# A change to a kernel

A Trainium2 kernel in Tile. Each change is traced through the code before it is run; then its result is given, and at the end why.

## The inputs

From the reference program:

~~~python
D_MODEL = 1024
BATCH = 1
SEQ = 512
DEPTH = 1
CHUNK = 64
EPS = 1e-6
POOL_WINDOWS = (2, 4, 8, 16)
POOL_WIDTH = D_MODEL
POOL_GROUP = POOL_WIDTH // len(POOL_WINDOWS)
LRU_WIDTH = D_MODEL
LRU_BLOCKS = 16
LRU_BLOCK = LRU_WIDTH // LRU_BLOCKS
CONV_WIDTH = 4
LRU_C = 8.0
SB_HEADS = 8
SB_HEAD_DIM = 128
SB_WIDTH = SB_HEADS * SB_HEAD_DIM
Q_BLOCK = 128
N_BRANCH = 3
IN_COLS = POOL_WIDTH + LRU_WIDTH + 3 * SB_WIDTH + N_BRANCH * D_MODEL
D_FF = ((8 * D_MODEL + 3 * 256 - 1) // (3 * 256)) * 256
kernel_name = "hybrid_pool_rglru_stickbreak_block"
_drawn_inputs = setup_inputs
def setup_inputs(seed: int = 0) -> dict:
    key = jax.random.key(seed)
    ks = jax.random.split(key, 24)
    f32 = jnp.float32
    nrm = lambda k, shape, s: jax.random.normal(k, shape, f32) * s
    u = jax.random.uniform(ks[13], (DEPTH, LRU_WIDTH), f32, minval=0.9, maxval=0.999)
    p = u ** (1.0 / LRU_C)
    lru_lambda = jnp.log(p) - jnp.log1p(-p)
    return {
        "x": nrm(ks[0], (BATCH, SEQ, D_MODEL), 1.0),
        "norm_mix": 1.0 + nrm(ks[1], (DEPTH, D_MODEL), 0.02),
        "w_in": nrm(ks[2], (DEPTH, D_MODEL, IN_COLS), D_MODEL ** -0.5),
        "b_gate": nrm(ks[3], (DEPTH, N_BRANCH * D_MODEL), 0.01),
        "w_pool": nrm(ks[4], (DEPTH, len(POOL_WINDOWS), POOL_GROUP, POOL_GROUP), POOL_GROUP ** -0.5),
        "pool_scale": 1.0 + nrm(ks[5], (DEPTH, POOL_WIDTH), 0.1),
        "conv_w": nrm(ks[6], (DEPTH, CONV_WIDTH, LRU_WIDTH), CONV_WIDTH ** -0.5),
        "conv_b": nrm(ks[7], (DEPTH, LRU_WIDTH), 0.01),
        "w_rg": nrm(ks[8], (DEPTH, LRU_BLOCKS, LRU_BLOCK, LRU_BLOCK), LRU_BLOCK ** -0.5),
        "b_rg": nrm(ks[9], (DEPTH, LRU_WIDTH), 0.01),
        "w_ig": nrm(ks[10], (DEPTH, LRU_BLOCKS, LRU_BLOCK, LRU_BLOCK), LRU_BLOCK ** -0.5),
        "b_ig": nrm(ks[11], (DEPTH, LRU_WIDTH), 0.01),
        "lru_lambda": lru_lambda,
        "q_norm": 1.0 + nrm(ks[14], (DEPTH, SB_HEAD_DIM), 0.02),
        "k_norm": 1.0 + nrm(ks[15], (DEPTH, SB_HEAD_DIM), 0.02),
        "w_branch": nrm(ks[16], (DEPTH, N_BRANCH, D_MODEL, D_MODEL), D_MODEL ** -0.5),
        "w_out": nrm(ks[17], (DEPTH, D_MODEL, D_MODEL), D_MODEL ** -0.5),
        "norm_ffn": 1.0 + nrm(ks[18], (DEPTH, D_MODEL), 0.02),
        "w_ffn_gate": nrm(ks[19], (DEPTH, D_MODEL, D_FF), D_MODEL ** -0.5),
        "w_ffn_up": nrm(ks[20], (DEPTH, D_MODEL, D_FF), D_MODEL ** -0.5),
        "w_ffn_down": nrm(ks[21], (DEPTH, D_FF, D_MODEL), D_FF ** -0.5),
    }
def setup_inputs(seed=0):
    import zlib
    import numpy as np
    out = dict(_drawn_inputs(seed))
    spreads = {}
    factors = {'norm_mix': 3.849,
     'b_gate': 8.0,
     'b_rg': 56.405,
     'b_ig': 48.043,
     'q_norm': 8.0,
     'k_norm': 8.0,
     'norm_ffn': 4.571,
     'conv_b': 6.204}
    for name, (base, spread) in spreads.items():
        noise = np.random.default_rng([zlib.crc32(name.encode()), seed]).standard_normal(out[name].shape)
        drawn = base * np.exp(spread * noise) if base else spread * noise
        out[name] = __import__('jax').numpy.asarray(drawn.astype(out[name].dtype))
    for name, factor in factors.items():
        out[name] = (out[name] * factor).astype(out[name].dtype)
    return out
~~~

## The kernel

This version passes the check below. Lines that stand in the diff are not repeated here, as marked.

~~~python
from contextlib import ExitStack
import concourse.bass as bass
import concourse.tile as tile
from concourse import mybir
from concourse.masks import make_identity
from concourse._compat import with_exitstack
F32 = mybir.dt.float32
F32R = mybir.dt.float32r
BF16 = mybir.dt.bfloat16
AF = mybir.ActivationFunctionType
ALU = mybir.AluOpType
AX = mybir.AxisListType
PSUM = bass.MemoryType.PSUM
P = 128
S = 512
D = 1024
KT = D // P
NS = S // P
DFF = 2816
NF = DFF // P
EPS = 1e-6
HD = 128
QSCALE = float(HD) ** -0.5
NEG = -1.0e30
VEC_SIZES = [
    ("norm_mix", 8), ("b_gate", 24), ("pool_scale", 8), ("conv_w", 32), ("conv_b", 8),
    ("b_rg", 8), ("b_ig", 8), ("lru_lambda", 8), ("q_norm", 1), ("k_norm", 1), ("norm_ffn", 8),
]
VOFF = {}
_o = 0
for _n, _s in VEC_SIZES:
# ... lines 32 to 39 stand in the diff
def layer_kernel(ctx: ExitStack, tc: tile.TileContext, x, xt, vecs, w_in, w_pool, w_rg, w_ig,
                 w_branch, w_out, w_fg, w_fu, w_fd, out):
    nc = tc.nc
    act = nc.scalar.activation
    dve = nc.vector
    cst = ctx.enter_context(tc.tile_pool(name="cst", bufs=1))
    wp = ctx.enter_context(tc.tile_pool(name="wp", bufs=3))
    mp = ctx.enter_context(tc.tile_pool(name="mp", bufs=8))
    specs = []
    def cols(ap, k0, nk, c0, nc_):
        return ap[k0 * P:(k0 + nk) * P, c0:c0 + nc_].rearrange("(k p) c -> p k c", p=P)
    def add_chunk256(key, ap, c0):
        specs.append((key + (0,), cols(ap, 0, 4, c0, 256), 4, 256))
# ... lines 53 to 59 stand in the diff
        add_chunk256(("br", br, c), w_branch[br], c * 256)
    def add_pool(g):
        add_chunk256(("pool", g), w_in, g * 256)
    def add_lru(c):
        add_chunk256(("lru", c), w_in, 1024 + c * 256)
    add_pool(0)
    add_pool(1)
    add_gate(0, 0)
    add_pool(2)
    add_gate(0, 1)
    add_pool(3)
    add_gate(0, 2)
    add_lru(0)
    add_branch(0, 0)
    add_gate(0, 3)
    for c in range(1, 4):
# ... lines 76 to 92 stand in the diff
    for c in range(4):
        add_chunk256(("out", c), w_out, c * 256)
    for c in range(NF // 2):
        add_chunk256(("fg", c), w_fg, c * 256)
        add_chunk256(("fu", c), w_fu, c * 256)
    for e in range(2):
        for k in range(NF // 2):
            specs.append((("fd", e, k), cols(w_fd, 2 * k, 2, e * 512, 512), 2, 512))
    ready = {}
    state = {"i": 0}
    def load_split(src, shape, name, hl_alloc, dma_only=False):
        raw = wp.tile(shape, F32, tag="raw", name="raw" + name)
        nc.sync.dma_start(raw, src)
        hi, lo = hl_alloc(name)
        def split():
            act(hi, raw, AF.Copy)
            dve.tensor_tensor(lo, raw, hi.bitcast(F32), ALU.subtract)
        if dma_only:
            return hi, lo, split
        split()
        return hi, lo
    def emit_next():
        i = state["i"]
        if i >= len(specs):
            return
        key, src, a, b = specs[i]
        state["i"] = i + 1
        if i == 0:
            hi = wp.tile([P, a, b], F32R, tag="whi", name="whi0")
            lo = wp.tile([P, a, b], F32R, tag="wlo", name="wlo0")
            raw = wp.tile([P, a, b], F32, tag="raw", name="raw0")
            state["first"] = lambda c: (
                nc.sync.dma_start(raw[:, c, :], src[:, c, :]),
                act(hi[:, c, :], raw[:, c, :], AF.Copy),
                dve.tensor_tensor(lo[:, c, :], raw[:, c, :], hi[:, c, :].bitcast(F32), ALU.subtract))
            ready[key] = hi, lo
            return
        ready[key] = load_split(src, [P, a, b], str(i), lambda n: (
            wp.tile([P, a, b], F32R, tag="whi", name="whi" + n),
            wp.tile([P, a, b], F32R, tag="wlo", name="wlo" + n)))
    def weights(*key):
        while key not in ready:
            emit_next()
        while len(ready) < 3 and state["i"] < len(specs):
            emit_next()
        return ready.pop(key)
    def mm3(ps, lh, ll, rh, rl, start, stop):
        nc.tensor.matmul(ps, lh, rh, start=start, stop=False)
        nc.tensor.matmul(ps, lh, rl, start=False, stop=False)
        nc.tensor.matmul(ps, ll, rh, start=False, stop=stop)
    vt = cst.tile([P, NV], F32, tag="vt", name="vt")
    nc.sync.dma_start(vt, vecs)
    def vcol(name, i=0):
        o = VOFF[name] + i
        return vt[:, o:o + 1]
    idn = cst.tile([P, P], F32, tag="idn", name="idn")
    make_identity(nc, idn)
    ones = cst.tile([P, P], F32, tag="ones", name="ones")
    nc.gpsimd.memset(ones, 1.0)
    def use_log_exp():
        if state.get("act") != "log_exp":
            tc.keep_in_program_order(nc.scalar.preload_act_table_set("natural_log_exp_and_others"))
            state["act"] = "log_exp"
    def rsqrt(y, ms, n, sfx):
        t = cst.tile([P, n], F32, tag="rsq" + sfx, name="rsq" + sfx)
        use_log_exp()
        act(t, ms, AF.Ln)
        act(t, t, AF.Exp, scale=-0.5)
        dve.tensor_tensor(y, t, t, ALU.mult)
        dve.tensor_tensor(y, y, ms, ALU.mult)
# ... lines 163 to 170 stand in the diff
        return slot(name, F32R)
    def split_hl(src, nm):
        h = slot_r(nm + "h")
        l = slot_r(nm + "l")
        act(h, src, AF.Copy)
        dve.tensor_tensor(l, src, h.bitcast(F32), ALU.subtract)
        return h, l
    bg = []
    def tick(n=1):
        for _ in range(n):
            if bg:
                bg.pop(0)()
    def chan_chunk(key, rhs, nticks=0, pool=pmm):
        pss = [pool.tile([P, S], F32, tag="mm", name="ps_" + "_".join(map(str, key)) + f"_{j}")
               for j in range(2)]
        for half in range(2):
            wh, wl = weights(*key, half)
            for j in range(2):
                for kk in range(4):
                    k = 4 * half + kk
                    cs = slice(j * P, (j + 1) * P)
                    mm3(pss[j], wh[:, kk, cs], wl[:, kk, cs], rhs[k][0], rhs[k][1],
                        k == 0, k == KT - 1)
                tick(nticks)
        return pss
    def merge(br, c, pss, gts):
        for j in range(2):
            if br == 0:
                m = mp.tile([P, S], F32, tag="m", name=f"m{c}{j}")
                dve.tensor_tensor(m, pss[j], gts[j], ALU.mult)
                merged.append(m)
            else:
                m = merged[2 * c + j]
                dve.tensor_tensor(gts[j], pss[j], gts[j], ALU.mult)
# ... lines 205 to 217 stand in the diff
        ht = []
        def make_h(k):
            hh = slot_r(f"hh{k}")
            hl = slot_r(f"hl{k}")
            gcol = vcol("norm_mix", k)
            act(hh, xts[k], AF.Copy, scale=gcol)
            dve.scalar_tensor_tensor(hl, xts[k], gcol, hh.bitcast(F32), ALU.mult, ALU.subtract)
            ht.append((hh, hl))
        emit_next()
        for k in range(4):
            if k % 2 == 0:
                state["first"](slice(k, k + 2))
            load_xt(k)
            make_h(k)
        emit_next()
        for k in range(4, KT):
            load_xt(k)
            make_h(k)
        emit_next()
        idb = cst.tile([P, P], BF16, tag="idb", name="idb")
        make_identity(nc, idb)
        mask = cst.tile([P, P], BF16, tag="mask", name="mask")
        nc.gpsimd.memset(mask, 0.0)
        nc.gpsimd.affine_select(out=mask, in_=mask, compare_op=ALU.is_gt, fill=NEG, base=0,
                                pattern=[[-1, P]], channel_multiplier=1)
        invpos = cst.tile([P, 16], F32, tag="invpos", name="invpos")
        for i in range(16):
            nc.gpsimd.memset(invpos[:, i:i + 1], 1.0 / (i + 1))
        wth = [ap1.tile([P, w], F32R, tag=f"wth{i}", name=f"wth{i}") for i, w in enumerate(WTW)]
        wtl = [ap1.tile([P, w], F32R, tag=f"wtl{i}", name=f"wtl{i}") for i, w in enumerate(WTW)]
        nc.gpsimd.memset(wth[2][:, 0:P].bitcast(F32), 0.0)
        nc.gpsimd.memset(wtl[2][:, 0:P].bitcast(F32), 0.0)
        rx16 = cst.tile([P, 16], F32, tag="rx16", name="rx16")
        rx2 = cst.tile([P, 16], F32, tag="rx2", name="rx2")
        rx = cst.tile([P, NS], F32, tag="rx", name="rx")
        rb = ap1.tile([P, S], F32, tag="rb", name="rb")
        def input_rms():
            ssq = cst.tile([P, NS, 2], F32, tag="ssqa", name="ssqa")
            ms = cst.tile([P, NS], F32, tag="msa", name="msa")
            for n, t in enumerate(staging("xs")):
                sj, ej = divmod(n, 2)
                nc.sync.dma_start(t, x[sj * P:(sj + 1) * P, ej * 512:(ej + 1) * 512])
                act(t, t, AF.Square, accum_out=ssq[:, sj, ej:ej + 1])
            dve.tensor_tensor(ms, ssq[:, :, 0], ssq[:, :, 1], ALU.add)
            dve.tensor_scalar(ms, ms, 1.0 / D, EPS, ALU.mult, ALU.add)
            rsqrt(rx, ms, NS, "a")
            bg[0:0] = [lambda: None, rms_broadcast]
        def rms_broadcast():
            ps = paux.tile([P, S], F32, tag="aux", name="rbps")
            for s in range(NS):
                dg = slot(f"dg{s}")
# ... lines 269 to 277 stand in the diff
        dve.tensor_scalar(qg, vcol("q_norm"), QSCALE, None, ALU.mult)
        lam = vt[:, VOFF["lru_lambda"]:VOFF["lru_lambda"] + 8]
        lt = [cst.tile([P, 8], F32, tag=f"lt{i}", name=f"lt{i}") for i in range(5)]
        nlam, eb, ex, s2, acc = lt
        dve.tensor_scalar(nlam, lam, -1.0, None, ALU.mult)
        dve.tensor_tensor(ex, nlam, lam, ALU.min)
        nc.gpsimd.memset(eb, 2.718281828459045)
        nc.gpsimd.tensor_tensor(ex, eb, ex, ALU.pow)
        dve.tensor_scalar(s2, ex, 2.0, None, ALU.add)
        dve.reciprocal(s2, s2)
        dve.tensor_tensor(ex, ex, s2, ALU.mult)
        dve.tensor_tensor(s2, ex, ex, ALU.mult)
        dve.tensor_scalar(acc, s2, 1.0 / 17, 1.0 / 15, ALU.mult, ALU.add)
        for n in (13, 11, 9, 7, 5, 3, 1):
            dve.tensor_tensor(acc, acc, s2, ALU.mult)
            dve.tensor_scalar(acc, acc, 1.0 / n, None, ALU.add)
        dve.tensor_tensor(acc, acc, ex, ALU.mult)
        dve.tensor_scalar(nlam, nlam, 0.0, 0.5, ALU.max, ALU.mult)
        dve.tensor_tensor(acc, acc, nlam, ALU.add)
        cpos = cst.tile([P, 8], F32, tag="cpos", name="cpos")
# ... lines 298 to 317 stand in the diff
        pool_w = {}
# ... lines 319 to 326 stand in the diff
        def evac_u(ps, name):
            u = slot(name)
            act(u, ps, AF.Copy)
            return u
        def pool_mean(g, j, u):
            w = 2 << g
            dve.tensor_tensor(u, u, rb, ALU.mult)
            prev, sh = u, 1
            while sh < w:
                nxt = slot(f"pw{g}{j}{sh}")
                dve.tensor_copy(nxt[:, 0:sh], prev[:, 0:sh])
                dve.tensor_tensor(nxt[:, sh:], prev[:, sh:], prev[:, 0:S - sh], ALU.add)
                prev = nxt
                sh *= 2
            dve.scalar_tensor_tensor(prev[:, 0:w - 1], prev[:, 0:w - 1], float(w),
                                     invpos[:, 0:w - 1], ALU.mult, ALU.mult)
            dve.scalar_tensor_tensor(u, prev, 1.0 / w, u, ALU.mult, ALU.subtract)
            ph = slot_r(f"ph{g}{j}")
            pl = slot_r(f"pl{g}{j}")
            act(ph, u, AF.Copy)
            dve.tensor_tensor(pl, u, ph.bitcast(F32), ALU.subtract)
            pool_p.setdefault(g, []).append((ph, pl))
        def pool_back(g, j):
            wh, wl = pool_w[g // 2]
            hl = pool_p[g]
            ps = paux.tile([P, S], F32, tag="aux", name=f"pps{g}{j}")
            for kk in range(2):
                k = 2 * (g % 2) + kk
                cs = slice(j * P, (j + 1) * P)
                mm3(ps, wh[:, k, cs], wl[:, k, cs], hl[kk][0], hl[kk][1], kk == 0, kk == 1)
            yh = slot_r(f"yph{g}{j}")
            yl = slot_r(f"ypl{g}{j}")
            sc = vcol("pool_scale", 2 * g + j)
            act(yh, ps, AF.Copy, scale=sc)
            dve.scalar_tensor_tensor(yl, ps, sc, yh.bitcast(F32), ALU.mult, ALU.subtract)
            ypool.append((yh, yl))
        def queue_pool_back(g):
            for j in range(2):
                bg.append(lambda j=j: pool_back(g, j))
            if g == 1:
                bg.append(lambda: load_pool_weights(1))
        def pool_chunk(g):
            pss = chan_chunk(("pool", g), ht, 1)
            us = [evac_u(pss[j], f"up{g}{j}") for j in range(2)]
            for j in range(2):
                bg.append(lambda j=j, u=us[j]: pool_mean(g, j, u))
            if g > 0:
                queue_pool_back(g - 1)
        def gate_evac(br, c, pss):
            gts = []
            for j in range(2):
                gt = slot(f"gt{br}{c}{j}")
                dve.tensor_tensor(gt, pss[j], rb, ALU.mult)
                state["act"] = "sigmoid"
                act(gt, gt, AF.Sigmoid, bias=vcol("b_gate", 8 * br + 2 * c + j))
                gts.append(gt)
            return gts
        lw = []
        def load_lru_weights():
            for nm, src in (("r", w_rg), ("i", w_ig)):
                raw = wp.tile([P, 8, P], F32, tag="raw", name="rawl" + nm)
                nc.gpsimd.memset(raw, 0.0)
                bd = src.rearrange("(t two) i j -> two i t j", two=2)
# ... lines 390 to 397 stand in the diff
        lru = {}
        def lru_conv(ct, u):
            dve.tensor_tensor(u, u, rb, ALU.mult)
            xc = slot(f"xc{ct}")
            dve.tensor_scalar(xc, u, vcol("conv_w", 24 + ct), vcol("conv_b", ct), ALU.mult, ALU.add)
            for d in range(1, 4):
                dve.scalar_tensor_tensor(xc[:, d:], u[:, 0:S - d], vcol("conv_w", 8 * (3 - d) + ct),
                                         xc[:, d:], ALU.mult, ALU.add)
            xh = slot_r(f"xch{ct}")
            xl = slot_r(f"xcl{ct}")
            act(xh, xc, AF.Copy)
            dve.tensor_tensor(xl, xc, xh.bitcast(F32), ALU.subtract)
            lru[ct] = [xc, xh, xl]
        def lru_gates(ct):
            xc, xh, xl = lru[ct]
            res = []
            for (hi, lo), bn, nm in ((lw[0], "b_rg", "r"), (lw[1], "b_ig", "i")):
                ps = paux.tile([P, S], F32, tag="aux", name=f"lg{nm}{ct}")
                mm3(ps, hi[:, ct, :], lo[:, ct, :], xh, xl, True, True)
                t = slot(f"lt{nm}{ct}")
                act(t, ps, AF.Sigmoid, bias=vcol(bn, ct))
                res.append(t)
            r, ig = res
            dve.tensor_tensor(ig, ig, xc, ALU.mult)
            lru[ct] = [r, ig]
        def lru_tanh(cts):
            state["act"] = "lru"
            for ct in cts:
                t = slot(f"th{ct}")
                act(t, lru[ct][0], AF.Tanh, scale=cpos[:, ct:ct + 1])
                lru[ct].append(t)
        def lru_exp(cts):
            for ct in cts:
                r = lru[ct][0]
                act(r, r, AF.Exp, scale=cneg[:, ct:ct + 1])
        def lru_sqrt(cts):
            for ct in cts:
                s_ = slot(f"sq{ct}")
                act(s_, lru[ct][2], AF.Sqrt)
                lru[ct].append(s_)
        ylru = {}
        def lru_scan(ct):
            e, ix, t, s_ = lru.pop(ct)
            dve.scalar_tensor_tensor(t, e, 1.0, t, ALU.add, ALU.mult)
            dve.tensor_scalar(t, t, -1.0, 1.0, ALU.mult, ALU.add)
            dve.scalar_tensor_tensor(s_, t, 1.0, s_, ALU.add, ALU.mult)
            dve.tensor_tensor(s_, s_, ix, ALU.mult)
            h = slot(f"h{ct}")
            dve.tensor_tensor_scan(h, t, s_, 0.0, ALU.mult, ALU.add)
            ylru[ct] = h
        lru_late = []
        def lru_chunk(c):
            pss = chan_chunk(("lru", c), ht, 1)
            cts = (2 * c, 2 * c + 1)
            for j in range(2):
                u = evac_u(pss[j], f"lu{c}{j}")
                bg.append(lambda ct=cts[j], u=u: lru_conv(ct, u))
            bg.extend(lru_late)
            lru_late[:] = [lambda ct=ct: lru_scan(ct) for ct in cts]
            bg.extend([lambda ct=ct: lru_gates(ct) for ct in cts])
            bg.extend([lambda f=f: f(cts) for f in (lru_tanh, lru_exp, lru_sqrt)])
        g0 = {}
        def gate0(c):
            g0[c] = gate_evac(0, c, chan_chunk(("gate", 0, c), ht, 1))
# ... lines 462 to 470 stand in the diff
        pool_chunk(3)
        queue_pool_back(3)
        bg.append(load_lru_weights)
        gate0(2)
        lru_chunk(0)
        branch0(0)
        gate0(3)
        for c in range(1, 4):
            lru_chunk(c)
            branch0(c)
        bg.extend(lru_late)
# ... lines 482 to 547 stand in the diff
                act(A, A, AF.Exp, scale=-1.0)
                act(A, A, AF.Ln, bias=1.0)
                dve.scalar_tensor_tensor(A, zz, 0.0, A, ALU.max, ALU.add)
                for t, c0, n in ZSEG.values():
                    if t == a:
                        seg = A[:, c0:c0 + n][:, ::-1]
                        dve.tensor_tensor_scan(seg, ones[:, 0:1].to_broadcast([P, n]), seg, 0.0,
                                               ALU.mult, ALU.add)
# ... lines 556 to 562 stand in the diff
                for n, (c0, blocks) in enumerate(((0, [(i, 0) for i in range(4)]),
                                                  (0, [(i, 1) for i in range(1, 4)]),
                                                  (P, [(3, 3), (2, 2), (3, 2)]))):
                    pt = paux.tile([P, S], F32, tag="aux", name=f"pw{h}_{n}")
                    for m, (i, k) in enumerate(blocks):
                        a, zc, _ = ZSEG[i]
                        zc += k * P
                        nc.tensor.transpose(pt[:, m * P:(m + 1) * P], st["A", a][:, zc:zc + P], idn)
                    w = len(blocks) * P
                    act(wth[n][:, c0:c0 + w], pt[:, 0:w], AF.Copy)
                    dve.tensor_tensor(wtl[n][:, c0:c0 + w], pt[:, 0:w],
                                      wth[n][:, c0:c0 + w].bitcast(F32), ALU.subtract)
            def yout():
# ... lines 576 to 615 stand in the diff
        merge(2, c, chan_chunk(("br", 2, c), ysb_hl), g2[c])
# ... lines 617 to 625 stand in the diff
        act(onesr, ones, AF.Copy)
        sqsum = hp.tile([P, S], F32, tag="sqsum", name="sqsum", bufs=1)
        x1 = []
        h2 = []
        for c in range(4):
            xr = []
            for j in range(2):
                t = scratch(f"xr{c}{j}")
                nc.sync.dma_start(t, xt[(2 * c + j) * P:(2 * c + j + 1) * P, :])
                xr.append(t)
            pss = chan_chunk(("out", c), mt)
            for j in range(2):
                k = 2 * c + j
                t = mp.tile([P, S], F32, tag="m", name=f"x1{k}")
# ... lines 640 to 646 stand in the diff
                h2.append((hh, hl))
                if k == 0:
                    act(sqsum, t, AF.Square)
                else:
                    sq = scratch(f"sq2{k}")
                    act(sq, t, AF.Square)
                    dve.tensor_tensor(sqsum, sqsum, sq, ALU.add)
        rb2 = hp.tile([P, S], F32, tag="rb2", name="rb2", bufs=1)
        def rms2():
            sh = slot_r("sqh")
            sl = slot_r("sql")
            act(sh, sqsum, AF.Copy)
            dve.tensor_tensor(sl, sqsum, sh.bitcast(F32), ALU.subtract)
            ps = pp.tile([P, S], F32, tag="mm", name="ps_rms2")
            nc.tensor.matmul(ps, onesr, sh, start=True, stop=False)
            nc.tensor.matmul(ps, onesr, sl, start=False, stop=True)
            ms = scratch("ms2")
            t = scratch("rst2")
            dve.tensor_scalar(ms, ps, 1.0 / D, EPS, ALU.mult, ALU.add)
            tc.keep_in_program_order(nc.scalar.preload_act_table_set("natural_log_exp_and_others"))
            act(t, ms, AF.Ln)
            act(t, t, AF.Exp, scale=-0.5)
            dve.tensor_tensor(rb2, t, t, ALU.mult)
            dve.tensor_tensor(rb2, rb2, ms, ALU.mult)
            dve.tensor_scalar(rb2, rb2, -0.5, 1.5, ALU.mult, ALU.add)
            dve.tensor_tensor(rb2, rb2, t, ALU.mult)
        acts = []
        bg.extend([lambda: None, rms2])
        for c in range(NF // 2):
            pg = chan_chunk(("fg", c), h2, 1)
            pu = chan_chunk(("fu", c), h2, 0, pp)
            for j in range(2):
                sg = scratch(f"sg{c}{j}")
                dve.tensor_tensor(sg, pg[j], rb2, ALU.mult)
                act(sg, sg, AF.Silu)
# ... lines 682 to 688 stand in the diff
                for j in range(4):
                    cs = slice(j * P, (j + 1) * P)
                    for kk in range(2):
                        k = 2 * kc + kk
                        mm3(pss[j], wh[:, kk, cs], wl[:, kk, cs], acts[k][0], acts[k][1],
                            k == 0, k == NF - 1)
            for j in range(4):
                c = 4 * e + j
                o = scratch(f"o{c}")
                dve.tensor_tensor(o, pss[j], rb2, ALU.mult)
                dve.tensor_tensor(o, o, x1[c], ALU.add)
                nc.sync.dma_start(out[c * P:(c + 1) * P, :], o)
_INS = ["x", "xt", "vecs", "w_in", "w_pool", "w_rg", "w_ig", "w_branch", "w_out",
        "w_ffn_gate", "w_ffn_up", "w_ffn_down"]
def kernel(**inputs):
    import numpy as _np
    import concourse.bacc as _bacc
    import concourse.tile as _tile
    from concourse import mybir as _mybir
    from concourse.bass_utils import run_bass_kernel_spmd as _run
    nc = _bacc.Bacc("TRN2", target_bir_lowering=False, num_devices=1)
    lay = {n: inputs[n][0] for n in _INS if n not in ("xt", "vecs")}
    lay["xt"] = inputs["x"][0].T
    lay["vecs"] = _np.concatenate([inputs[n].reshape(-1, P) for n, _ in VEC_SIZES]).T
    arrays, args = {}, []
    for name in _INS:
        a = _np.ascontiguousarray(lay[name])
        arrays[f"in_{name}_dram"] = a
        args.append(nc.dram_tensor(f"in_{name}_dram", a.shape, _mybir.dt.from_np(a.dtype),
                                   kind="ExternalInput").ap())
    o = nc.dram_tensor("out_0_dram", (D, S), F32, kind="ExternalOutput").ap()
    with _tile.TileContext(nc) as tc:
        layer_kernel(tc, *args, o)
    r = _run(nc, [arrays], core_ids=[0])
    return _np.ascontiguousarray(r.results[0]["out_0_dram"].T)[None]
~~~

## The check

Each version is built for the chip and then run in the instruction-level simulator with its race detector on. The run must end, and the outputs must be finite and agree with the reference within bounds. A version can fail by a data race, a semaphore race, a deadlock, NaN or inf, wrong values, a read of memory that it has not written, or a refusal by the build. The simulator fills memory that was never written with NaN and refuses most reads of bytes that still belong to an earlier tile. Tile gives a tile its slot at its first write; tiles of one tag take their slots in the order in which the code first writes them, while other ready work may be reordered; a deadlock over slots is found when the kernel is built. The race detector takes semaphore waits and drains, with what follows from them, as order. Queue order serves between TensorE's matmuls and transposes, except in the row-tile case below; on another engine it does not order a compute instruction's write after an earlier compute instruction's read, whatever the distance. It also counts as data races, when nothing orders them, two engines on one PSUM bank and 32-partition quadrant, reads included; two matmuls from different row tiles of one tiling mode into one bank and quadrant; and two Pool instructions in which different Q7 cores both read or both write the same 16 partitions, the cores being counted from each operand's start partition. A wait on an engine's compute instruction covers its earlier compute instructions. Most reads of SBUF or PSUM bytes last written under another tensor's name are refused, padding included.

## Change 1, to the kernel above

~~~diff
--- before.py
+++ after.py
@@ -32,8 +32,9 @@
     VOFF[_n] = _o
     _o += _s
 NV = _o
-ZSEG = {3: (0, 0, 512), 0: (1, 0, 128), 2: (1, 128, 384), 1: (1, 512, 256)}
-ZW = (512, 768)
+ZSEG = {3: (0, 0, 512), 0: (1, 0, 128), 2: (1, 128, 384), 1: (2, 0, 256)}
+ZORDER = ((3,), (0, 2), (1,))
+ZW = (512, 512, 256)
 WTSEG = {0: (0, 0, 0), 1: (1, 0, 1), 3: (2, 0, 2), 2: (2, 256, 2)}
 WTW = (512, 384, 512)
 @with_exitstack
@@ -53,7 +54,9 @@
         specs.append((key + (1,), cols(ap, 4, 4, c0, 256), 4, 256))
     def add_qkv(g):
         for t in range(3):
-            add_chunk256(("qkv", g, t), w_in, 2048 + t * 1024 + g * 256)
+            for kp in range(4):
+                specs.append((("qkv", g, t, kp),
+                              cols(w_in, 2 * kp, 2, 2048 + t * 1024 + g * 512, 512), 2, 512))
     def add_gate(br, c):
         add_chunk256(("gate", br, c), w_in, 5120 + br * 1024 + c * 256)
     def add_branch(br, c):
@@ -76,17 +79,13 @@
         add_lru(c)
         add_branch(0, c)
     add_qkv(0)
-    for c in range(2):
+    for c in range(3):
         add_gate(1, c)
         add_branch(1, c)
     add_qkv(1)
-    for c in range(2, 4):
-        add_gate(1, c)
-        add_branch(1, c)
-    add_qkv(2)
-    add_gate(2, 0)
-    add_qkv(3)
-    for c in range(1, 4):
+    add_gate(1, 3)
+    add_branch(1, 3)
+    for c in range(4):
         add_gate(2, c)
     for c in range(4):
         add_branch(2, c)
@@ -163,8 +162,8 @@
         dve.tensor_scalar(y, y, -0.5, 1.5, ALU.mult, ALU.add)
         dve.tensor_tensor(y, y, t, ALU.mult)
     merged = []
-    sp = ctx.enter_context(tc.tile_pool(name="sp", bufs=52))
-    pmm = ctx.enter_context(tc.tile_pool(name="pmm", bufs=3, space=PSUM))
+    sp = ctx.enter_context(tc.tile_pool(name="sp", bufs=56))
+    pmm = ctx.enter_context(tc.tile_pool(name="pmm", bufs=4, space=PSUM))
     def slot(name, dt=F32):
         return sp.tile([P, S], dt, tag="s", name=name)
     def slot_r(name):
@@ -205,13 +204,11 @@
                 dve.tensor_tensor(m, m, gts[j], ALU.add)
     with ExitStack() as mix:
         ap1 = mix.enter_context(tc.tile_pool(name="ap1", bufs=1))
-        pz = mix.enter_context(tc.tile_pool(name="pz", bufs=1, space=PSUM))
+        pz = mix.enter_context(tc.tile_pool(name="pz", bufs=2, space=PSUM))
         paux = mix.enter_context(tc.tile_pool(name="paux", bufs=2, space=PSUM))
         def staging(nm):
-            a = ap1.tile([P, 4, S], F32, tag="qk", name=nm, bufs=1)
-            return [a[:, k, :] for k in range(4)] + [
-                ap1.tile([P, S], F32, tag=t, name=f"{nm}{t}{i}", bufs=2)
-                for t in ("A0", "A1") for i in range(2)]
+            ab = [ap1.tile([P, 4, S], F32, tag=t, name=nm + t) for t in ("q", "k")]
+            return [ab[k // 4][:, k % 4, :] for k in range(KT)]
         xts = staging("xt")
         def load_xt(k):
             nc.sync.dma_start(xts[k], xt[k * P:(k + 1) * P, :])
@@ -269,9 +266,8 @@
                 dve.tensor_scalar(dg[:, 0:P], idn, rx[:, s:s + 1], None, ALU.mult)
                 nc.tensor.matmul(ps[:, s * P:(s + 1) * P], ones, dg[:, 0:P], start=True, stop=True)
             dve.tensor_copy(rb, ps)
-            for t in range(2):
-                for j in range(2):
-                    dve.tensor_copy(rx16.rearrange("p (t s j) -> p t s j", t=2, j=2)[:, t, :, j], rx)
+            for j in range(4):
+                dve.tensor_copy(rx16.rearrange("p (s j) -> p s j", j=4)[:, :, j], rx)
             dve.tensor_tensor(rx2, rx16, rx16, ALU.mult)
             dve.tensor_scalar(rx2, rx2, 1.0 / HD, None, ALU.mult)
         qg = cst.tile([P, 1], F32, tag="qg", name="qg")
@@ -298,20 +294,19 @@
         cneg = cst.tile([P, 8], F32, tag="cneg", name="cneg")
         dve.tensor_scalar(cpos, acc, 8.0, None, ALU.mult)
         dve.tensor_scalar(cneg, acc, -16.0, None, ALU.mult)
-        def tok_chunk(key, nticks=0):
-            pss = [pmm.tile([P, 2, 256], F32, tag="mm", name="ps_" + "_".join(map(str, key)) + f"_{j}")
-                   for j in range(2)]
-            for half in range(2):
-                wh, wl = weights(*key, half)
-                for h in range(2):
-                    for s in (2 * h, 2 * h + 1):
-                        ts_ = slice(s * P, (s + 1) * P)
-                        for kk in range(4):
-                            k = 4 * half + kk
-                            mm3(pss[h][:, s % 2, :], ht[k][0][:, ts_], ht[k][1][:, ts_],
-                                wh[:, kk, :], wl[:, kk, :], k == 0 and s % 2 == 0,
-                                k == KT - 1 and s % 2 == 1)
-                    tick(nticks)
+        def tok_chunk(key):
+            pss = [pmm.tile([P, S], F32, tag="mm", name="ps_" + "_".join(map(str, key)) + f"_{j}")
+                   for j in range(NS)]
+            for kp in range(4):
+                wh, wl = weights(*key, kp)
+                for s in range(NS):
+                    ts_ = slice(s * P, (s + 1) * P)
+                    for kk in range(2):
+                        k = 2 * kp + kk
+                        mm3(pss[s], ht[k][0][:, ts_], ht[k][1][:, ts_], wh[:, kk, :], wl[:, kk, :],
+                            k == 0, k == KT - 1)
+                    if s % 2 == 1:
+                        tick()
             return pss
         ypool = []
         pool_p = {}
@@ -319,8 +314,8 @@
         def load_pool_weights(h):
             raw = wp.tile([P, 4, 256], F32, tag="raw", name=f"rawp{h}")
             nc.sync.dma_start(raw, w_pool[2 * h:2 * h + 2].rearrange("g (k p) c -> p (g k) c", p=P))
-            hi = ap1.tile([P, 4, 256], F32R, tag="lhr", name=f"wph{h}", bufs=1)
-            lo = ap1.tile([P, 4, 256], F32R, tag="llr", name=f"wpl{h}", bufs=1)
+            hl = ap1.tile([P, 2, 4, 256], F32R, tag="q", name=f"wphl{h}")
+            hi, lo = hl[:, 0], hl[:, 1]
             act(hi, raw, AF.Copy)
             dve.tensor_tensor(lo, raw, hi.bitcast(F32), ALU.subtract)
             pool_w[h] = (hi, lo)
@@ -390,8 +385,8 @@
                 for two in range(2):
                     q = slice(64 * two, 64 * two + 64)
                     nc.sync.dma_start(raw[q, :, q], bd[two])
-                hi = ap1.tile([P, 8, P], F32R, tag="lh" + nm, name="lh" + nm)
-                lo = ap1.tile([P, 8, P], F32R, tag="ll" + nm, name="ll" + nm)
+                hl = ap1.tile([P, 2, 8, P], F32R, tag={"r": "q", "i": "k"}[nm], name="lw" + nm)
+                hi, lo = hl[:, 0], hl[:, 1]
                 act(hi, raw, AF.Copy)
                 dve.tensor_tensor(lo, raw, hi.bitcast(F32), ALU.subtract)
                 lw.append((hi, lo))
@@ -462,9 +457,9 @@
         def branch0(c):
             merge(0, c, chan_chunk(("br", 0, c), ypool, 1), g0.pop(c))
         pool_chunk(0)
-        load_pool_weights(0)
         input_rms()
         pool_chunk(1)
+        load_pool_weights(0)
         gate0(0)
         pool_chunk(2)
         gate0(1)
@@ -482,66 +477,64 @@
         ysb = {}
         ysb_hl = {}
         def qkv_group(g):
-            nticks = 1
-            qk = ap1.tile([P, 2, NS, 256], F32, tag="qk", name=f"qk{g}", bufs=1)
-            ssq = ap1.tile([P, 16], F32, tag="assq", name=f"assq{g}", bufs=2)
-            rs = ap1.tile([P, 16], F32, tag="ars", name=f"ars{g}", bufs=2)
-            for t in range(2):
-                pss = tok_chunk(("qkv", g, t), nticks)
-                for h in range(2):
-                    act(qk[:, t, 2 * h:2 * h + 2, :], pss[h], AF.Copy)
-                    sq = slot(f"sq{g}{t}{h}")
-                    act(sq, qk[:, t, 2 * h:2 * h + 2, :].rearrange("p a b -> p (a b)"), AF.Square)
-                    dve.tensor_reduce(ssq[:, 8 * t + 4 * h:8 * t + 4 * h + 4],
+            qk, rss = [], []
+            for t, tag in ((0, "q"), (1, "k")):
+                tile_ = ap1.tile([P, NS, 512], F32, tag=tag, name=f"{tag}{g}")
+                ssq = ap1.tile([P, 16], F32, tag="assq", name=f"assq{g}{t}", bufs=2)
+                rs = ap1.tile([P, 16], F32, tag="ars", name=f"ars{g}{t}", bufs=4)
+                pss = tok_chunk(("qkv", g, t))
+                for s in range(NS):
+                    act(tile_[:, s, :], pss[s], AF.Copy)
+                    sq = slot(f"sq{g}{t}{s}")
+                    act(sq, tile_[:, s, :], AF.Square)
+                    dve.tensor_reduce(ssq[:, 4 * s:4 * s + 4],
                                       sq.rearrange("p (a b) -> p a b", b=HD), AX.X, ALU.add)
-            dve.tensor_tensor(ssq, ssq, rx2, ALU.mult)
-            dve.tensor_scalar(ssq, ssq, EPS, None, ALU.add)
-            rsqrt(rs, ssq, 16, f"q{g}")
-            dve.tensor_tensor(rs, rs, rx16, ALU.mult)
+                dve.tensor_tensor(ssq, ssq, rx2, ALU.mult)
+                dve.tensor_scalar(ssq, ssq, EPS, None, ALU.add)
+                rsqrt(rs, ssq, 16, f"q{g}{t}")
+                dve.tensor_tensor(rs, rs, rx16, ALU.mult)
+                qk.append(tile_)
+                rss.append(rs)
             v = []
-            queue_attention(g, qk, v, rs)
-            pss = tok_chunk(("qkv", g, 2), nticks)
-            for h in range(2):
-                vh = slot_r(f"v{g}{h}h")
-                vl = slot_r(f"v{g}{h}l")
-                for i in range(2):
-                    act(vh[:, 256 * i:256 * i + 256], pss[h][:, i, :], AF.Copy,
-                        scale=rx[:, 2 * h + i:2 * h + i + 1])
-                for i in range(2):
-                    c = slice(256 * i, 256 * i + 256)
-                    dve.scalar_tensor_tensor(vl[:, c], pss[h][:, i, :], rx[:, 2 * h + i:2 * h + i + 1],
-                                             vh[:, c].bitcast(F32), ALU.mult, ALU.subtract)
+            queue_attention(g, qk, v, rss)
+            pss = tok_chunk(("qkv", g, 2))
+            for s in range(NS):
+                vh = slot_r(f"v{g}{s}h")
+                vl = slot_r(f"v{g}{s}l")
+                rc = rx[:, s:s + 1]
+                act(vh, pss[s], AF.Copy, scale=rc)
+                dve.scalar_tensor_tensor(vl, pss[s], rc, vh.bitcast(F32), ALU.mult, ALU.subtract)
                 v.append((vh, vl))
-        def head_tasks(g, j, qk, v, rs):
-            h = 2 * g + j
+        def head_tasks(g, j, qk, v, rss):
+            h = 4 * g + j
+            hd = slice(j * HD, (j + 1) * HD)
             st = {}
             def scale():
                 for t in range(2):
-                    blk = qk[:, t, :, j * HD:(j + 1) * HD]
-                    r = rs.rearrange("p (t s j) -> p t s j", t=2, j=2)[:, t, :, j:j + 1]
+                    blk = qk[t][:, :, hd]
+                    r = rss[t].rearrange("p (s j) -> p s j", j=4)[:, :, j:j + 1]
                     dve.tensor_tensor(blk, blk, r.to_broadcast([P, NS, HD]), ALU.mult)
             def trans():
                 for t, gcol in ((0, qg), (1, vcol("k_norm"))):
                     pt = paux.tile([P, S], F32, tag="aux", name=f"pq{h}{t}")
                     for s in range(NS):
-                        nc.tensor.transpose(pt[:, s * P:(s + 1) * P],
-                                            qk[:, t, s, j * HD:(j + 1) * HD], idn)
+                        nc.tensor.transpose(pt[:, s * P:(s + 1) * P], qk[t][:, s, hd], idn)
                     a = slot_r(f"qkh{h}{t}")
                     b = slot_r(f"qkl{h}{t}")
                     act(a, pt, AF.Copy, scale=gcol)
                     dve.scalar_tensor_tensor(b, pt, gcol, a.bitcast(F32), ALU.mult, ALU.subtract)
                     st[t] = (a, b)
             def scores(a):
-                z = pz.tile([P, 512 * (a + 1)], F32, tag=f"z{a}", name=f"z{h}_{a}")
+                z = pz.tile([P, S], F32, tag="z", name=f"z{h}_{a}")
                 qh, ql = st[0]
                 kh, kl = st[1]
-                for i in ((3,), (0, 2, 1))[a]:
+                for i in ZORDER[a]:
                     _, c0, n = ZSEG[i]
                     ii = slice(i * P, (i + 1) * P)
                     w = max(n, 256)
                     mm3(z[:, c0:c0 + w], qh[:, ii], ql[:, ii], kh[:, 0:w], kl[:, 0:w], True, False)
                     nc.tensor.matmul(z[:, c0 + n - P:c0 + n], idb, mask, start=False, stop=True)
-                A = ap1.tile([P, ZW[a]], F32, tag=f"A{a}", name=f"A{h}_{a}", bufs=2)
+                A = ap1.tile([P, S], F32, tag="A", name=f"A{h}_{a}", bufs=5)[:, 0:ZW[a]]
                 zz = z[:, 0:ZW[a]]
                 act(A, zz, AF.Abs)
                 use_log_exp()
@@ -556,7 +549,7 @@
                 dve.tensor_tensor(A, zz, A, ALU.subtract)
                 st["A", a] = A
             def expw():
-                for a in range(2):
+                for a in range(3):
                     A = st["A", a]
                     act(A, A, AF.Exp)
             def wtrans():
@@ -576,40 +569,41 @@
                 ps = paux.tile([P, S], F32, tag="aux", name=f"py{h}")
                 for n, k in enumerate((0, 1, 2, 3)):
                     t, c0, q0 = WTSEG[k]
-                    vh, vl = v[k // 2]
-                    vs = slice((k % 2) * 256 + j * HD, (k % 2) * 256 + (j + 1) * HD)
+                    vh, vl = v[k]
                     ws = slice(c0, c0 + (4 - q0) * P)
-                    mm3(ps[:, q0 * P:], vh[:, vs], vl[:, vs], wth[t][:, ws], wtl[t][:, ws],
+                    mm3(ps[:, q0 * P:], vh[:, hd], vl[:, hd], wth[t][:, ws], wtl[t][:, ws],
                         n == 0, n == 3)
-                if g < 2:
+                if g == 0:
                     y = slot(f"ysb{h}")
                     dve.tensor_copy(y, ps)
                     ysb[h] = y
                 else:
                     ysb_hl[h] = split_hl(ps, f"ys{h}")
-            return scale, trans, lambda: scores(0), lambda: scores(1), expw, wtrans, yout
+            return (scale, trans, lambda: scores(0), lambda: scores(1), lambda: scores(2), expw,
+                    wtrans, yout)
         def queue_attention(g, *qkv):
-            a, b = head_tasks(g, 0, *qkv), head_tasks(g, 1, *qkv)
-            nop = lambda: None
-            bg.extend([nop, a[0], b[0], a[1], a[2], a[3], b[1], a[4], b[2], a[5], b[3], a[6],
-                       nop, b[4], nop, b[5], nop, b[6]])
+            at = (0, 1, 2, 3, 4, 6, 7, 9)
+            period = 6
+            todo = {}
+            for j in range(4):
+                for p, f in zip(at, head_tasks(g, j, *qkv)):
+                    todo.setdefault(period * j + p, []).append(f)
+            bg.append(lambda: None)
+            for p in range(max(todo) + 1):
+                bg.append(lambda fs=todo.get(p, ()): [f() for f in fs])
         def gate_branch(br, cs):
             for c in cs:
                 gts = gate_evac(br, c, chan_chunk(("gate", br, c), ht, 1))
                 merge(br, c, chan_chunk(("br", br, c), ylru_hl, 1), gts)
         qkv_group(0)
         ylru_hl = [split_hl(ylru.pop(ct), f"yl{ct}") for ct in range(KT)]
-        gate_branch(1, (0, 1))
+        gate_branch(1, (0, 1, 2))
         qkv_group(1)
-        gate_branch(1, (2, 3))
-        qkv_group(2)
-        def gate2(c, n=1):
-            return gate_evac(2, c, chan_chunk(("gate", 2, c), ht, n))
-        g2 = [gate2(0)]
+        gate_branch(1, (3,))
+        g2 = [gate_evac(2, c, chan_chunk(("gate", 2, c), ht, 1)) for c in range(3)]
         for h in range(4):
             bg.append(lambda h=h: ysb_hl.update({h: split_hl(ysb.pop(h), f"ys{h}")}))
-        qkv_group(3)
-        g2 += [gate2(1), gate2(2, 2), gate2(3, 2)]
+        g2.append(gate_evac(2, 3, chan_chunk(("gate", 2, 3), ht, 2)))
         tick(len(bg))
     mt = []
     for c in range(4):
@@ -617,9 +611,9 @@
         for j in range(2):
             mt.append(split_hl(merged[2 * c + j], f"mt{c}{j}"))
     with ExitStack() as ffn:
-        hp = ffn.enter_context(tc.tile_pool(name="hp", bufs=16))
+        hp = ffn.enter_context(tc.tile_pool(name="hp", bufs=8))
         tp = ffn.enter_context(tc.tile_pool(name="tp", bufs=6))
-        pp = ffn.enter_context(tc.tile_pool(name="pp", bufs=5, space=PSUM))
+        pp = ffn.enter_context(tc.tile_pool(name="pp", bufs=4, space=PSUM))
         def scratch(name):
             return tp.tile([P, S], F32, tag="t", name=name)
         onesr = cst.tile([P, P], F32R, tag="onesr", name="onesr")
@@ -640,7 +634,7 @@
                 dve.tensor_tensor(t, pss[j], xr[j], ALU.add)
                 x1.append(t)
                 gcol = vcol("norm_ffn", k)
-                hh = hp.tile([P, S], F32R, tag="h", name=f"h2h{k}")
+                hh = slot_r(f"h2h{k}")
                 hl = hp.tile([P, S], F32R, tag="h", name=f"h2l{k}")
                 act(hh, t, AF.Copy, scale=gcol)
                 dve.scalar_tensor_tensor(hl, t, gcol, hh.bitcast(F32), ALU.mult, ALU.subtract)
@@ -682,7 +676,7 @@
                 dve.tensor_tensor(sg, sg, pu[j], ALU.mult)
                 acts.append(split_hl(sg, f"a{c}{j}"))
         for e in range(2):
-            pss = [(pmm if e == 1 and j < 3 else pp).tile([P, S], F32, tag="mm", name=f"pd{e}{j}")
+            pss = [(pmm if e == 1 else pp).tile([P, S], F32, tag="mm", name=f"pd{e}{j}")
                    for j in range(4)]
             for kc in range(NF // 2):
                 wh, wl = weights("fd", e, kc)
~~~

### Trace

**Step 1. Inventory, in the diff's order.**
- `ZSEG`, `ZORDER`, `ZW`: row block 1 moves from columns 512:768 of tile 1 to a third score tile.
- `add_qkv`: 512-column chunks over 2 k-tiles, key `("qkv", g, t, kp)`. The spec order becomes qkv0, gate/branch 1 c0..2, qkv1, gate/branch 1 c3, gate 2 c0..3, branch 2.
- `sp` 52→56, `pmm` 3→4.
- `pz` bufs 2; `staging` now uses tags `q` and `k`.
- `rx16` index order becomes (s j).
- `tok_chunk`: four one-bank tiles and 8 ticks.
- Pool and LRU weights move into tags `q` and `k`.
- `load_pool_weights(0)` moves after `pool_chunk(1)`.
- `qkv_group`, `head_tasks`, `queue_attention`: four heads per group; `A` has bufs 5, `ars` 4.
- Two groups instead of four.
- FFN: `hp` 16→8, `pp` 5→4, `h2h` moves to `sp`, and `pd1` is wholly in `pmm`.

**Step 2. PSUM banks.** Mix phase: `pmm` 4 + `z` 2 + `paux` 2 = 8. FFN: `pmm` 4 + `pp` 4 = 8. A partition has 8 banks of 2 KiB, so both phases fit exactly.

**Step 3. SBUF bytes.**
- `wp`: 3 tags × 3 × 4096 = 36864. `mp`: 16384. `sp`: 56 × 2048 = 114688.
- `ap1`: q and k 16384, wth/wtl 11264, rb 2048, A 10240, assq/ars 6 × 64 = 384; total 40320.
- `cst`: about 3360 with 32-byte padding. Its `rsqq` tags remain four of 64 bytes.
- The mix total is 211616. The trn2 figure is about 208 KiB = 212992.
- The old FFN phase held 36864 + 16384 + 106496 + 3360, plus `hp` 36864 and `tp` 12288, which is 212256, and it built. The new mix phase is smaller.
- The new FFN phase has `hp` 20480 + `tp` 12288 = 32768, below `ap1`. Space holds.

**Step 4. Weight keys and shapes.** `weights(*key, kp)` asks for `("qkv", g, t, kp)`, which `add_qkv` produces. [P,2,512] is 4096 bytes, the size of the other `raw`/`whi` tiles. `k = 2 * kp + kk` runs 0..7. Columns `2048 + t*1024 + g*512` hold heads 4g..4g+3. Calls follow the spec order, so `ready` does not grow past the 3 slots.

**Step 5. Tag `q` (one slot): can an earlier tenant be used after the next one is written?** `bg` is run by hand; `chan_chunk` ticks 4 times.
- xt is read by `make_h`, then xs by Square in `input_rms`. `bg` = [nop, rms_broadcast, mean00, mean01], emptied by `pool_chunk(1)`.
- wphl0 is written next. `gate0(0)` runs mean10, mean11, back00, back01.
- After `pool_chunk(2)`: mean20, mean21, back10, back11, load1. `gate0(1)` runs the first four, and `pool_chunk(3)` runs load1. wphl0's last reader, back11, comes before wphl1.
- Seven tasks then stand. `gate0(2)` takes 4; `lru_chunk(0)` takes back30, back31 and `load_lru_weights`. wphl1 is finished before `lwr`.
- LRU: 7 tasks, then branch0(0) and gate0(3) bring the queue to 0. chunk 1 → 9, branch → 5, chunk 2 → 1+9, branch → 6, chunk 3 → 2+9, branch → 7: scan4, scan5, gates6, gates7, tanh, exp, sqrt. `lru_late` makes 9.
- `tok_chunk(("qkv",0,0))` ticks 8, so both remaining gates tasks run before the first write of q0. k0 follows the same gates. The second chunk pops scan7.

Each tenant is 8192 bytes, and each part of it is written before it is read.

**Step 6. Does group 1 overwrite q0 too early?** `queue_attention` adds 1 + 28 = 29 entries to an empty queue. The v chunk ticks 8, leaving 21; three gate/branch pairs tick 24. Group 0 is empty before `qkv_group(1)`. All eight `ylru` entries exist by `ylru.pop`.

**Step 7. Is `v` filled before `yout`?** `v` is empty when queued. The v chunk pops nop and p0..p6, and head 0's `yout` is p9, so the appends come first. In group 1: 29 − 8 − 8 − 12 = 1, plus 4 splits = 5; the last gate ticks 8. `ysb_hl` then holds keys 0..7.

**Step 8. Head schedule.** Offsets are 0,1,2,3,4,6,7,9 at period 6. Head j's `wtrans` (7) precedes head j+1's `scores(0)` (8), so at most 3 of the 5 `A` slots are live. `yout` (9) precedes the next `wtrans` (13), so `wth` is not overwritten early. At p7, `wtrans` and the next `trans` take `paux` tiles one after another, each read before another is needed.

**Step 9. Score tiles and written bits.** On trn2 `start=True` clears the bits of the whole bank on the 32-partition quadrants that its output touches.
- a=1: block 0 writes 0:256 and adds its mask in 0:128. Block 2 then starts on 128:512, and block 0's data stays because only bits are cleared.
- a=2: block 1 writes 0:256, mask at 128:256, and `zz` reads 0:256.
- a=0 writes 512.

No unwritten column is read. In `wtrans`, (2,2) reads 384:512 of A1 and (1,1) reads 128:256 of A2; both are inside `ZW`. The two loops over a, `expw` and the `ZSEG.values()` scan, cover tile 2.

**Step 10. Norm indexing.** `sq` viewed as (4, 128) fills `ssq[:, 4*s:4*s+4]`, so the index is 4s+j. `rx16` puts `rx[s]` there, and `rss[t]` is read as (s j). All 16 columns are written. Four `ars` tiles have four slots; `assq` is done after each `rsqrt`. `v[k]` is token block k and `hd` selects the head.

**Step 11. Is `sp` = 56 enough, or does the build deadlock?**
- Entry to group 0: ht 16 + ylru 4 + gated tiles 8 + conv tiles 6 = 34.
- Late group 0: ht 16 + yl 16 + v 8 + ysb 3 + qk 4 + gates 2 = 49.
- Group 1 at p13: ht 16 + yl 16 + ysb 4 + v 8 + head 4's split 2 + gates 2 + qk 4 = 52. After that chunk the 16 yl slots go.
- FFN: at most acts 44 + h2h 8 = 52.

The code's own order never needs more than 56. `pmm`: `tok_chunk` holds 4, and its ticks take only `paux` and `z`. `pp`: four for `pd0` after the pu tiles are read. `hp`: eight `h2l`, eight slots.

**Step 12. Operand legality and order.** Each [P,512] matmul output is one bank. Views such as `hl[:, 0]` keep partition as dim 0, and no Pool instruction touches PSUM. Semaphores stay with Tile, which also serialises two engines on one bank.

**Step 13. Weighing.** No fault was found. The riskiest new access is q0 overwriting the LRU gate weights in the single `q` slot. The two `tick()` calls per `kp` in `tok_chunk` close it, as they issue gates6 and gates7 before `act(tile_[:, s, :], pss[s], AF.Copy)`. Next is the 52 of 56 slot peak. The forecast is that the version should pass.

Verdict before the run: it passes the check (chance of passing: 88 in 100).

### Result

The version passed the check.

## Why change 1 passed

A near version deadlocked:

~~~text
DeadlockException: Deadlock detected!
Tile xsq_294 (needed by I-296, InstDMACopy from kernel.py::256) is waiting for a slot of tag 'q' of pool 'ap1' (bufs=1); all of that tag's slots are held by wphl0_289.
Tile ps_pool_2_0_544 (needed by I-552, InstMatmult from kernel.py::139) is waiting for a slot of tag 'mm' of pool 'pmm' (bufs=4); all of that tag's slots are held by ps_gate_0_0_0_428, ps_gate_0_0_1_429, ps_pool_1_0_322, ps_pool_1_1_323.
Tile whi9_578 (needed by I-580, InstActivation from kernel.py::107) is waiting for a slot of tag 'whi' of pool 'wp' (bufs=3); all of that tag's slots are held by whi6_432, whi7_488, whi8_548.
[cut]
~~~

From that version to this one:

~~~diff
--- before.py
+++ after.py
@@ -458,7 +458,7 @@
             merge(0, c, chan_chunk(("br", 0, c), ypool, 1), g0.pop(c))
         pool_chunk(0)
-        load_pool_weights(0)
         input_rms()
         pool_chunk(1)
+        load_pool_weights(0)
         gate0(0)
         pool_chunk(2)
~~~

Tag `q` of pool `ap1` has one slot, shared by `xtq`, `xsq`, `wphl0`, `wphl1`, `lwr` and the q tiles. The near version breaks it between `xsq` and `wphl0`.

The near version called `load_pool_weights(0)` before `input_rms()`, so `wphl0` took the slot first. Its last readers are `pool_back(1, 0)` and `pool_back(1, 1)`. They need `pool_mean`, which multiplies by `rb`. `rb` comes from `rms_broadcast`, which needs `rx`, and `rx` needs the squares of `x` loaded into `xsq`. The message shows this cycle: `xsq_294` waits for tag `q`, held by `wphl0_289`. The full `pmm` and `whi` slots are likely consequences: `gate_evac` multiplies by `rb`, so the two gate tiles stay held. The pool evacuation is a plain `act` copy that does not read `rb`, and the message does not say why its tiles are still held.

Here `input_rms()` writes `xsq` first. Its DMA and Square tasks depend on nothing in `wphl0`, so the slot frees. `load_pool_weights(0)`, now after `pool_chunk(1)`, is still issued ahead of `pool_back(0, 0)`, which `gate0(0)` ticks. The deciding rule comes from the settled build behaviour: tiles of one tag get slots in the order of their first writes, so with one slot an earlier tenant must be releasable without a later one.

On a chip. No chip run of this version is shown, and a pass in the simulator leaves that open.

The trace in hindsight. The forecast was right. Step 5 decided it: it puts `xs` before `wphl0` and follows the later tenants of `q` up to q0. Its queue counts recount correctly: seven tasks before `gate0(2)`, nine before group 0, eight ticks in the first `tok_chunk`. The totals 211616 and 212256 bytes and the peak of 52 `sp` slots also hold.

Step 5 does not state that the reverse order closes a cycle through `rb`, and step 13 ranks q0 over the LRU weights as the riskiest access instead. The pass settles the doubts over space and over `sp` at 56.

To carry over. When tiles with different roles are merged into a tag with one slot, list them in first-write order and check that the last reader of each needs no result computed from a later tenant of that slot.
